# A change to a kernel

A Trainium2 kernel in raw Bass. Each change is traced through the code before it is run; then its result is given, and at the end why.

## The inputs

From the reference program:

~~~python
D_MODEL = 1024
BATCH = 1
SEQ = 256
DEPTH = 2
DEC_BATCH = 1
DEC_SEQ = 1024
PAST_LEN = 256
GRID_W = 64
N_EVEN = (DEPTH + 1) // 2
N_ODD = DEPTH // 2
A_WIDTH = D_MODEL // 2
A_GROUPS = 4
A_GROUP_DIM = A_WIDTH // A_GROUPS
CHUNK = 128
B_HEADS = 4
B_DK = (D_MODEL // 2) // B_HEADS
B_DV = (D_MODEL // 2) // B_HEADS
RET_CHUNK = 128
ROPE_BASE = 10000.0
ROPE_PAIRS_AXIS = B_DK // 4
POOL_WINDOWS = (2, 4, 8, 16)
POOL_GROUPS = len(POOL_WINDOWS)
POOL_DIM = D_MODEL // POOL_GROUPS
D_FF = 4 * D_MODEL
EPS = 1e-6
QK_W = B_HEADS * B_DK
V_W = B_HEADS * B_DV
IN_SPLITS = (A_WIDTH, 2 * A_WIDTH, 2 * A_WIDTH + QK_W, 2 * A_WIDTH + 2 * QK_W,
             2 * A_WIDTH + 2 * QK_W + V_W, 2 * A_WIDTH + 2 * QK_W + 2 * V_W)
IN_WIDTH = 2 * A_WIDTH + 2 * QK_W + 3 * V_W
OUT_WIDTH = A_WIDTH + V_W
kernel_name = "hybrid_gmlp_retention_pool_diffusion_step"
_drawn_inputs = setup_inputs
def setup_inputs(seed: int = 0) -> dict:
    key = jax.random.key(seed)
    ks = jax.random.split(key, 24)
    f32 = jnp.float32
    nrm = lambda k, shape, s: jax.random.normal(k, shape, f32) * s
    gammas = 1.0 - 2.0 ** (-5.0 - jnp.arange(B_HEADS, dtype=f32))
    decay_base = jnp.log(-jnp.log(gammas))
    return {
        "x_prompt": nrm(ks[0], (BATCH, SEQ, D_MODEL), 1.0),
        "x_sample": nrm(ks[1], (DEC_BATCH, DEC_SEQ, D_MODEL), 1.0),
        "state_ret": nrm(ks[2], (DEC_BATCH, N_EVEN, 2, B_HEADS, B_DK, B_DV), 0.5),
        "c": nrm(ks[3], (DEC_BATCH, D_MODEL), 1.0),
        "c_ctx": nrm(ks[4], (D_MODEL,), 1.0),
        "ada_w": nrm(ks[5], (DEPTH, D_MODEL, 6 * D_MODEL), 0.5 * D_MODEL ** -0.5),
        "ada_b": nrm(ks[6], (DEPTH, 6 * D_MODEL), 0.01),
        "norm_mix": 1.0 + nrm(ks[7], (DEPTH, D_MODEL), 0.05),
        "norm_mlp": 1.0 + nrm(ks[8], (DEPTH, D_MODEL), 0.05),
        "mlp_w1": nrm(ks[9], (DEPTH, D_MODEL, D_FF), D_MODEL ** -0.5),
        "mlp_w2": nrm(ks[10], (DEPTH, D_FF, D_MODEL), D_FF ** -0.5),
        "ev_w_in": nrm(ks[11], (N_EVEN, D_MODEL, IN_WIDTH), D_MODEL ** -0.5),
        "ev_w_s": nrm(ks[12], (N_EVEN, A_GROUPS, CHUNK, CHUNK), CHUNK ** -0.5),
        "ev_b_s": 1.0 + nrm(ks[13], (N_EVEN, A_GROUPS, CHUNK), 0.1),
        "ev_vnorm": 1.0 + nrm(ks[14], (N_EVEN, A_GROUPS, A_GROUP_DIM), 0.05),
        "ev_decay": decay_base[None, None, :] + nrm(ks[15], (N_EVEN, 2, B_HEADS), 0.1),
        "ev_w_out": nrm(ks[16], (N_EVEN, OUT_WIDTH, D_MODEL), OUT_WIDTH ** -0.5),
        "od_w_pool": nrm(ks[17], (N_ODD, POOL_GROUPS, POOL_DIM, POOL_DIM), POOL_DIM ** -0.5),
        "od_pool_scale": 1.0 + nrm(ks[18], (N_ODD, D_MODEL), 0.1),
        "final_norm": 1.0 + nrm(ks[19], (D_MODEL,), 0.05),
    }
def setup_inputs(seed=0):
    import zlib
    import numpy as np
    out = dict(_drawn_inputs(seed))
    spreads = {}
    factors = {'ev_b_s': 3.946,
     'ev_vnorm': 7.988,
     'state_ret': 2.749,
     'norm_mlp': 2.959,
     'od_pool_scale': 3.259}
    for name, (base, spread) in spreads.items():
        noise = np.random.default_rng([zlib.crc32(name.encode()), seed]).standard_normal(out[name].shape)
        drawn = base * np.exp(spread * noise) if base else spread * noise
        out[name] = __import__('jax').numpy.asarray(drawn.astype(out[name].dtype))
    for name, factor in factors.items():
        out[name] = (out[name] * factor).astype(out[name].dtype)
    return out
~~~

## The kernel

This version passes the check below. Parts that the changes do not touch are left out, as marked.

~~~python
import numpy as np
import concourse.bass as bass
from concourse import mybir
F32 = mybir.dt.float32
F32R = mybir.dt.float32r
ALU = mybir.AluOpType
ACT = mybir.ActivationFunctionType
P = 128
D = 1024
DT = D // P
SAMPLE, PROMPT = 1024, 256
T = SAMPLE + PROMPT
# ... lines 13 to 16 left out
F = 4096
UC = 256
NCH = F // UC
HT = UC // P
NMOD = 6 * DT
# ... lines 22 to 25 left out
TB = [(0, 512, 1), (512, 512, 1), (1024, 256, 0)]
NTB = len(TB)
# ... lines 28 to 41 left out
IN_GROUPS = [NT if tok else NTB * HT for _, _, _, tok in IN_UNITS]
# ... lines 43 to 45 left out
ADA_BATCH = NMOD // NCH
ADA_IN_UNITS = {0: 0, 3: 1, 4: 2, 5: 3, 6: 4, 7: 5, 8: 6, 9: 7}
ADA_IN = ADA_BATCH * len(ADA_IN_UNITS)
ADA_L0 = NMOD - 2 * DT
ADA_OUT_TILES = [range(n, min(n + ADA_BATCH, ADA_L0)) for n in range(ADA_IN, ADA_L0, ADA_BATCH)]
# ... lines 51 to 53 left out
OUT_TOTAL_AT = {8: 0, 14: 1, 19: 2}
# ... lines 55 to 58 left out
BATCHES_IN = len(ADA_IN_UNITS)
BATCHES_L0 = BATCHES_IN + len(ADA_OUT_TILES)
# ... lines 61 to 63 left out
END_BLOCKS = (2, 0, 1)
BY_END = [(t, d) for t in END_BLOCKS for d in range(DT)]
BY_OUT = BY_PAIR[:PAIRS * (N_OUT - 1)] + [(t, DT - HT + f) for t in END_BLOCKS for f in range(HT)]
FIRST_TILE = [0, 2, 6, NT]
# ... lines 68 to 171 left out
def after(eng, sem, n):
    if isinstance(n, int) and n <= 0:
        return
    eng.wait_ge(sem, n)
def build(nc, ctx, x_prompt, x_sample, state_ret, c, c_ctx, ada_w, ada_b, norm_mix, norm_mlp, mlp_w1, mlp_w2,
# ... lines 177 to 185 left out
    X = at("X", A_X, [P, DT, T])
# ... lines 187 to 195 left out
    ada_two = {4: X[:, :, 512:1024], 0: hL_f[:, :, 512:1024], 6: at("ada0_m", A_M, [P, DT, 2 * UC])[:, :, :], 2: hH_f[:, :, 512:1024]}
# ... lines 197 to 259 left out
    ident = csm[:, 0:P]
    edges = csm[:, P + 2:P + 66].rearrange("p (g s e) -> p g s e", g=4, s=2)
    vec = small("vec", [P, 68])
    adab = small("adab", [P, 2 * NMOD])
    sc2 = small("sc2", [P, DT, 2])
    mod = small("mod", [P, 2, NMOD, 2])
# ... lines 266 to 279 left out
    ones = small("ones", [P, P])
    r_b = [at(f"relu{i}", A_AD + 3 + 2 * i, [P, 512]) for i in range(3)]
    G_KB = {"G1": (A_X, A_X + 8), "G2": (A_X + 16, A_X + 24), "G3": (A_X + 32, A_M), "G4": (A_M + 8, A_M + 16)}
    gH = {g: at(f"{g}H", a, [P, HD, 512], F32R) for g, (a, _) in G_KB.items()}
    gL = {g: at(f"{g}L", b, [P, HD, 512], F32R) for g, (_, b) in G_KB.items()}
    gF = {g: at(f"{g}F", b, [P, HD, 512]) for g, (_, b) in G_KB.items()}
# ... lines 286 to 291 left out
    qsH = [at(f"qsH{c}", a, [P, 4, 512], F32R) for c, (a, _) in enumerate(SUM_KB)]
    qsL = [at(f"qsL{c}", b, [P, 4, 512], F32R) for c, (_, b) in enumerate(SUM_KB)]
    qsF = [at(f"qsF{c}", b, [P, 4, 512]) for c, (_, b) in enumerate(SUM_KB)]
# ... lines 295 to 299 left out
    ada_st = [at("ada_st_in", A_AD, [P, DT, ADA_BATCH * P]), at("ada_st_mlp", A_E, [P, DT, ADA_BATCH * P])]
    ada_acc = [at("ada_acc_in", A_V + 8, [P, ADA_BATCH, 2, P]), at("ada_acc_mlp", A_AD, [P, ADA_BATCH, 2, P])]
    kx = [at(f"kx{i}", A_V + 4 * i, [P, 2, HEADS, P]) for i in range(2)]
    gt = [at(f"gt{i}", A_V + 4 * i, [P, 2, 2, UC]) for i in range(2)]
    S = [[at("SF0", A_AD, [P, HEADS, P]), at("SF1", A_AD + 2, [P, HEADS, P])],
         [at("SB0", A_M + 18, [P, HEADS, P]), at("SB1", A_V + 8, [P, HEADS, P])]]
    state_slot = [at(f"state_slot{n}", (A_L + 4 * (n - 2) if n < 7 else A_H), [P, 2, HEADS, P]) for n in range(2, SLOT_END)]
    assert base + off[0] * KB <= nc.sbuf_usable_end, (base + off[0] * KB, nc.sbuf_usable_end)
# ... lines 308 to 314 stand in the diff
    g_dram = nc.dram_tensor("gate_spill", [4, P, NT, UC], F32, kind="Internal").ap()
    m_dram = nc.dram_tensor("mid_spill", [NSUP, len(PIECES), P, 2, 512], F32, kind="Internal").ap()
    ada_v = [ada_w[l].rearrange("(k p) f -> p k f", p=P) for l in range(2)]
    win_v = ev_w_in[0].rearrange("(k p) f -> p k f", p=P)
# ... lines 319 to 336 left out
    w_raw, w_hi, w_lo, a_raw, a_acc, a_mm = sem("w_raw"), sem("w_hi"), sem("w_lo"), sem("a_raw"), sem("a_acc"), sem("a_mm")
    a_col = sem("a_col")
# ... lines 339 to 342 left out
    sp_mm, t_ok, a_ok, a_hi, a_lo, a_spilled = (sem("sp_mm"), sem("t_ok"), sem("a_ok"), sem("a_hi"), sem("a_lo"),
# ... lines 344 to 377 left out
    def cols(tb):
        t0, w, _ = TB[tb]
        return slice(t0, t0 + w)
# ... lines 381 to 386 left out
    def pair_pass(out, w_hi_ap, w_lo_ap, m_hi_ap, m_lo_ap, first, last, weights_moving=False, chained=False):
        if weights_moving:
            terms = ((m_hi_ap, w_hi_ap), (m_hi_ap, w_lo_ap), (m_lo_ap, w_hi_ap))
        else:
            terms = ((w_hi_ap, m_hi_ap), (w_hi_ap, m_lo_ap), (w_lo_ap, m_hi_ap))
# ... lines 392 to 397 stand in the diff
    ROW_BANK = bank[6]
    NTH = {1: 0, 2: 1, 3: 2}
    STAT = {1: 3, 2: 9, 3: 6}
    MLP_NTH = {1: 0, 3: 1}
# ... lines 402 to 444 left out
    def sum_full(s, i, c):
        return s4[:, :] if isinstance(s, int) and s == 0 and (i, c) == (4, 0) else qsF[c][:, i - 1, :]
    def rows_of(m, i):
        return m[:, :].rearrange("p (k n) -> p k n", k=HT)[:, :, 512 * i:512 * (i + 1)]
    def slot_free(U):
# ... lines 450 to 455 left out
        if U == U_POOL:
            return (m1_mm[0], NTB * HT * NCH)
        if U == U_POOL + 1:
            return (m2_mm[0], products(0, NCH))
# ... lines 460 to 462 left out
    def _(sp):
# ... lines 464 to 483 left out
        def ada_load(batch, pr, l, col, tiles=ADA_BATCH):
            after(sp, a_acc, ADA_OPS * batch)
            sp.dma_start(ada_st[pr][:, :, 0:tiles * P], ada_v[l][:, :, bass.ds(col, tiles * P)]).then_inc(a_raw, 16)
# ... lines 487 to 500 left out
        for tb in range(NTB):
# ... lines 502 to 506 left out
            sp.dma_start(x_dram[:, :, cols(tb)], X[:, :, cols(tb)]).then_inc(x_spilled, 16)
        for v in range(N_IN):
# ... lines 509 to 511 left out
            if v in ADA_IN_UNITS:
                b = ADA_IN_UNITS[v]
                ada_load(b, 0, 0, (2 * DT + ADA_BATCH * b) * P)
# ... lines 515 to 536 left out
            if v == 10:
                sp.wait_ge(a_acc, ADA_OPS * BATCHES_IN)
# ... lines 539 to 593 left out
        for tb in range(NTB):
            sp.wait_ge(sc_mm, min(4 * (tb + 1), NT))
            sp.wait_ge(qd_ok, 2 * min(4 * (tb + 1), NT))
            sp.dma_start(X[:, :, cols(tb)], x_dram[:, :, cols(tb)]).then_inc(x_back[tb], 16)
# ... lines 598 to 633 left out
        def first_stores(s, c):
# ... lines 635 to 641 left out
            elif c == 0:
                sp.wait_ge(w_lo, U_ONE + NCH)
                sp.wait_ge(q_add, 4 * (NCH - PLAIN))
# ... lines 645 to 657 left out
        for i in range(2):
            sp.dma_start(x_dram[:, HD * i:HD * (i + 1), :], X[:, HD * i:HD * (i + 1), :]).then_inc(x_kept, 16)
# ... lines 660 to 675 left out
        for p, ds, signal in (("5", slice(0, 3), x_kept), ("6", slice(3, 4), x_kept), ("7", slice(4, 6), x_again),
# ... lines 677 to 681 left out
            sp.dma_start(X[:, ds, :], x_dram[:, ds, :]).then_inc(signal, 16)
# ... lines 683 to 686 left out
        for name in PIECES:
            sp.wait_ge(*out_done(name, (NCH if name in ("B11", "B21", "B22", "p", "T1") else NCH - 2)))
# ... lines 689 to 713 left out
    def _(act):
# ... lines 715 to 736 left out
        def evict_last(d):
            act.wait_ge(xt_mm, 2 * DT + d + 1)
            nc.scalar.activation(X[:, d, cols(2)], x_bank(2, d)[:, 0:PROMPT], ACT.Copy).then_inc(xt_act, 1)
# ... lines 740 to 760 left out
        act.dma_start(ada_rows[0:2 * NMOD, :], ada_b.rearrange("l (k p) -> (l k) p", p=P)).then_inc(const_in, 16)
# ... lines 762 to 806 left out
        G, gates = 0, 0
        for ui, (kind, half, _, tok) in enumerate(IN_UNITS):
            for g in range(IN_GROUPS[ui]):
# ... lines 810 to 825 left out
                act.wait_ge(in_mm, G // HT * HT + HT if ui == 0 else G + 1)
# ... lines 827 to 864 left out
                if kind in ("gf", "gb") and g % (NT // 2) == NT // 2 - 1:
                    act.wait_ge(in_ev, G)
# ... lines 867 to 904 left out
        def tile_sd(q, nth):
            c, j0, j1 = STAT[q], FIRST_TILE[nth], FIRST_TILE[nth + 1]
            act.wait_ge(n_sq, NT * NTH[q] + j1)
            nc.scalar.activation(ysum[:, j0:j1, c + 1], ysum[:, j0:j1, c], ACT.Sqrt, bias=eps_t[:, :], scale=1.0 / D).then_inc(n_sd, 1)
# ... lines 909 to 921 left out
        def pooled_hi(n):
            nth, g = UNITS[n]
            w, cond = TB[END_BLOCKS[nth]][1:]
            for f in range(HT):
# ... lines 926 to 928 left out
                nc.scalar.activation(pF[:, f, 0:w], bank[2 + f][:, 0:w], ACT.Identity, scale=gain[2][:, d, cond:cond + 1],
                                     bias=zt[:, d, cond:cond + 1]).then_inc(p_full, 1)
# ... lines 931 to 947 left out
        def mlp(l, ch, first=False, last=False):
# ... lines 949 to 983 left out
        def mlp_fast(l, ch):
# ... lines 985 to 993 left out
            def high(name, src=None):
                hi, _, full = hidden(name)
# ... lines 996 to 1102 left out
        def first_pass(s, c):
# ... lines 1104 to 1121 left out
            act.wait_ge(m_dve, d0 if isinstance(s, int) and c == 1 else d0 - 2)
# ... lines 1123 to 1143 left out
        def second_pass(s, plain=False):
            act.wait_ge(m2_mm[1], PER2 * s) if not isinstance(s, int) or s > 0 else act.wait_ge(m_mm, first_mm(NCH - 1) + 9)
# ... lines 1146 to 1192 left out
        act.wait_ge(m_mm, first_mm(NCH - 1) + M_AT["4"])
# ... lines 1194 to 1197 left out
        act.wait_ge(m_mm, first_mm(NCH - 1) + M_AT["3"])
# ... lines 1199 to 1217 left out
    def _(pool):
# ... lines 1219 to 1223 left out
        nc.gpsimd.memset(ones[:, :], 1.0).then_inc(fill_ok, 1)
# ... lines 1225 to 1232 left out
        for ui, (kind, half, _, tok) in enumerate(IN_UNITS):
# ... lines 1234 to 1260 left out
        for k in range(NT + 2):
# ... lines 1262 to 1267 left out
            if n >= 0:
# ... lines 1269 to 1274 left out
                nc.gpsimd.tensor_tensor(y0, y0, y1, ALU.add).then_inc(b_ok, 1)
# ... lines 1276 to 1279 left out
        def band_tables():
# ... lines 1281 to 1291 left out
            for i, c0 in enumerate((PADW, P)):
                nc.gpsimd.tensor_tensor(bandE[i][:, :, :], bandT[:, :, c0:c0 + PADW], edges[:, :, i, :], ALU.mult).then_inc(band_step, 1)
            pool.wait_ge(band_step, 15)
            nc.gpsimd.tensor_tensor(bandM[:, :, PADW:PADW + P], bandT[:, :, PADW:PADW + P],
                                    ident.unsqueeze(1).to_broadcast([P, 4, P]), ALU.subtract).then_inc(band_step, 1)
            for i, c0 in enumerate((0, P - PADW)):
                nc.gpsimd.tensor_tensor(bandE[i][:, :, :], bandE[i][:, :, :],
                                        ident[:, c0:c0 + PADW].unsqueeze(1).to_broadcast([P, 4, PADW]), ALU.subtract).then_inc(band_step, 1)
# ... lines 1300 to 1303 left out
            for i, c0 in enumerate((0, P)):
                nc.gpsimd.tensor_copy(bandS[i][:, :, c0:c0 + PADW], bandE[i][:, :, :]).then_inc(band_step, 1)
# ... lines 1306 to 1311 left out
        def mlp(l, ch, first=False, last=False):
# ... lines 1313 to 1317 left out
        def mlp_fast(l, ch):
# ... lines 1319 to 1323 left out
            nc.gpsimd.tensor_tensor(s1, a21, a22, ALU.add).then_inc(s_add[l], 1)
# ... lines 1325 to 1338 left out
        mlp(0, NCH - 1, last=True)
# ... lines 1340 to 1345 left out
        def quarter_add(full, tb, d, k):
            pool.wait_ge(h_lo, GRP * 3 if tb == 1 else GRP * 2 + DT + d + 1)
            nc.gpsimd.tensor_tensor(full[:, k, :], h_part(3, 0, d, tb).bitcast(F32), h_part(3, 1, d, tb).bitcast(F32),
                                    ALU.add).then_inc(g_add, 1)
# ... lines 1350 to 1353 left out
        def next_sums(ch, c, m0=None):
# ... lines 1355 to 1361 left out
            nc.gpsimd.tensor_tensor(f1, a21, a22, ALU.add).then_inc(q_add, 1)
# ... lines 1363 to 1374 left out
        def first_pass(s, c):
            ch = 2 * s + c
            sum1_lo(ch, 4)
            if not (isinstance(s, int) and c == 1):
# ... lines 1379 to 1384 left out
        def sum2(s, i, cs=range(2)):
            for c in cs:
# ... lines 1387 to 1390 left out
                a, b, op = {1: (a21, a22, ALU.add), 2: (f[0], a11, ALU.subtract), 3: (a11, a21, ALU.subtract),
# ... lines 1392 to 1400 left out
        def second_pass(s, plain=False):
            if not isinstance(s, int) or s > 0:
# ... lines 1403 to 1436 left out
        for i, p in ((1, "5"), (2, "6"), (3, "7")):
            pool.wait_ge(m_mm, first_mm(NCH - 1) + M_AT[p])
# ... lines 1439 to 1455 left out
    def _(dve):
        V = nc.vector
# ... lines 1458 to 1460 left out
            V.reciprocal(ysum[:, n0:n1, 2], ysum[:, n0:n1, 1]).then_inc(rstd_ok, 1)
        def gains(q):
            l, m = q // 2, q % 2
            v0 = (32 if m else 16) + DT * l
# ... lines 1465 to 1476 stand in the diff
            V.tensor_copy(X[:, d, cols(tb)], x_bank(tb, d)[:, 0:TB[tb][1]]).then_inc(xt_ev, 1)
        def pair_mods(p):
            dve.wait_ge(row_mm, p + 1)
            js = slice(2 * p, 2 * p + 2)
            V.tensor_tensor(mod[:, 0, 0:2 * DT, :].rearrange("p (s j) c -> p s j c", s=2)[:, :, js, :],
                            ADA_BANK[:, 0:4 * DT].rearrange("p (s j c) -> p s j c", s=2, c=2)[:, :, js, :],
                            adab[:, 0:2 * DT].rearrange("p (s j) -> p s j", s=2)[:, :, js].unsqueeze(3).to_broadcast([P, 2, 2, 2]),
                            ALU.add).then_inc(pair_mod if p < 3 else mod_ok, 1)
            dve.wait_ge(pair_mod, p + 1) if p < 3 else dve.wait_ge(mod_ok, 1)
            V.scalar_tensor_tensor(out=gain[0][:, js, :], in0=mod[:, 0, DT + 2 * p:DT + 2 * p + 2, :], scalar=1.0,
                                   in1=vec[:, 16 + 2 * p:18 + 2 * p].unsqueeze(2).to_broadcast([P, 2, 2]),
                                   op0=ALU.add, op1=ALU.mult).then_inc(pair_gain if p < 3 else gain_ok, 1)
            dve.wait_ge(pair_gain, p + 1) if p < 3 else dve.wait_ge(gain_ok, 1)
        def modulated(tb, d):
            w, cond = TB[tb][1:]
# ... lines 1492 to 1498 left out
            V.scalar_tensor_tensor(out=hs_b[i % 2][:, 0:w], in0=X[:, d, cols(tb)], scalar=gain[0][:, d, cond:cond + 1],
                                   in1=x_row(tb)[:, 0:w], op0=ALU.mult, op1=ALU.mult).then_inc(hs_ok, 1)
        def lower(tb, d):
            w, cond = TB[tb][1:]
            i = DT * tb + d
            dve.wait_ge(h_hi, i + 1)
            V.scalar_tensor_tensor(out=hL[:, d, cols(tb)], in0=hs_b[i % 2][:, 0:w], scalar=shift(0, d, cond),
# ... lines 1506 to 1517 stand in the diff
                acc = ada_acc[pr][:, 0:tiles, cond, :]
                src = ada_st[pr][:, k, 0:tiles * P].rearrange("p (j n) -> p j n", j=tiles)
                if k == 0:
                    V.tensor_scalar(acc, src, sc2[:, k, cond:cond + 1], None, ALU.mult).then_inc(a_acc, 1)
                else:
                    dve.wait_ge(a_acc, ADA_OPS * batch + i - 1)
                    V.scalar_tensor_tensor(out=acc, in0=src, scalar=sc2[:, k, cond:cond + 1], in1=acc,
                                           op0=ALU.mult, op1=ALU.add).then_inc(a_acc, 1)
        def update(mm, n, ev, src, gate_ap, t, d, own=None):
# ... lines 1527 to 1529 left out
            V.scalar_tensor_tensor(out=X[:, d, cols(t)], in0=src[:, 0:TB[t][1]], scalar=gate_ap, in1=X[:, d, cols(t)],
                                   op0=ALU.mult, op1=ALU.add).then_inc(ev, 1)
        def summed_unit(unit, done, first, k0, k1):
            for k in range(k0, k1):
                dve.wait_ge(ada0_in[ada0_half(unit, k)], 16)
                for c in range(2):
# ... lines 1536 to 1538 left out
                    else:
                        dve.wait_ge(done, first + 2 * k + c - 1)
                        V.scalar_tensor_tensor(out=ada_sum[unit][:, c, :], in0=ada0(unit)[:, k, :], scalar=sc2[:, k, c:c + 1],
                                               in1=ada_sum[unit][:, c, :], op0=ALU.mult, op1=ALU.add).then_inc(done, 1)
        for d in range(DT):
            x_evict(0, d)
            if d == VEC_AT:
# ... lines 1546 to 1548 left out
                V.tensor_copy(adab[:, :], bank[4][:, 0:2 * NMOD]).then_inc(vec_ev, 1)
# ... lines 1550 to 1611 left out
        for half in range(HT):
            ui = 3 + half
            b = ADA_IN_UNITS[ui]
            for g6 in range(NTB * HT):
                i, tb = NTB * HT * half + g6, g6 // HT
                g, w = HT * half + g6 % HT, TB[tb][1]
# ... lines 1618 to 1620 left out
                V.scalar_tensor_tensor(out=ga[i % 2][:, 0:w].rearrange("p (c i) -> p c i", **chunks),
# ... lines 1622 to 1624 left out
                                       op0=ALU.mult, op1=ALU.add).then_inc(t_ok, 1)
                dve.wait_ge(t_ok, i + 1)
                dve.wait_ge(in_ev, IN_CUM[ui] + g6 + 1)
# ... lines 1628 to 1631 left out
        for hd in range(2 * HEADS):
            dve.wait_ge(swap_in[hd % 2], 32 * (hd // 2 + 1))
            V.tensor_tensor(swap[hd % 2][:, :], swap[hd % 2][:, :], rope[:, 1, :], ALU.mult).then_inc(rot_s, 1)
            dve.wait_ge(rot_s, hd + 1)
            dve.wait_ge(rot_c, hd + 1)
            V.tensor_tensor(qk[:, hd, 0:SAMPLE], qk[:, hd, 0:SAMPLE], swap[hd % 2][:, :], ALU.add).then_inc(rot_ok, 1)
# ... lines 1638 to 1645 stand in the diff
        for j, st in enumerate(ADVANCE):
            for d in range(2):
                dve.wait_ge(kt_mm, 2 * j + d + 1)
                after(dve, kv_mm, 2 * (j - 2) + d + 1)
                V.tensor_tensor(kx[j % 2][:, d, :, :], bank[4 + d][:, :].rearrange("p (h e) -> p h e", h=HEADS),
                                kd[:, 4 * d:4 * d + 4].unsqueeze(2).to_broadcast([P, HEADS, P]), ALU.mult).then_inc(kx_ok, 1)
            for d in range(2):
# ... lines 1653 to 1658 left out
                for h in range(HEADS):
                    e = V.scalar_tensor_tensor(out=dst[:, h, :], in0=src[:, h, :], scalar=cd[:, 4 * d + h:4 * d + h + 1],
                                               in1=bank[6 + d][:, h * P:(h + 1) * P], op0=ALU.mult, op1=ALU.add)
# ... lines 1662 to 1704 left out
        def tile_rs(q, nth):
            c, j0, j1 = STAT[q], FIRST_TILE[nth], FIRST_TILE[nth + 1]
            dve.wait_ge(n_sd, NTB * MLP_NTH[q] + nth + 1)
            V.reciprocal(ysum[:, j0:j1, c + 2], ysum[:, j0:j1, c + 1]).then_inc(n_rs, 1)
        def norm_scaled(q, nth, d):
            tb, i = END_BLOCKS[nth], DT * nth + d
            w, cond = TB[tb][1:]
            dve.wait_ge(n_row, NTB * MLP_NTH[q] + nth + 1)
            after(dve, h_lo, GRP * TURN[q] + i - 1 if i > 1 else 0)
            V.scalar_tensor_tensor(out=XG[q][i % 2][:, 0:w], in0=X[:, d, cols(tb)], scalar=gain[q][:, d, cond:cond + 1],
                                   in1=ROW_BANK[:, 0:w], op0=ALU.mult, op1=ALU.mult).then_inc(n_xg, 1)
        def norm_lower(q, nth, d):
            tb, i = END_BLOCKS[nth], DT * nth + d
            dve.wait_ge(h_hi, GRP * TURN[q] + i + 1)
            V.scalar_tensor_tensor(out=h_part(q, 1, d, tb), in0=XG[q][i % 2][:, 0:TB[tb][1]], scalar=shift(q, d, TB[tb][2]),
                                   in1=h_part(q, 0, d, tb).bitcast(F32), op0=ALU.add, op1=ALU.subtract).then_inc(h_lo, 1)
# ... lines 1721 to 1746 left out
        def out_update(i):
# ... lines 1748 to 1750 left out
            update(out_mm, i + 1, out_ev, bank[OUT_BANK[i]], mod[:, 0, 2 * DT + d, TB[t][2]:TB[t][2] + 1], t, d)
        for i in range(PAIRS * (N_OUT - 1)):
            out_update(i)
            if i in ADA_OUT_AT:
                b, part = ADA_OUT_AT[i]
                ada_part(BATCHES_IN + b, 1, part, 4, len(ADA_OUT_TILES[b]))
# ... lines 1757 to 1759 left out
        for nth in range(NTB):
# ... lines 1761 to 1765 left out
                if (nth, d) == (0, 4):
                    out_update(PAIRS * N_OUT - 3)
                if (nth, d) == (1, 2):
                    out_update(PAIRS * N_OUT - 1)
# ... lines 1770 to 1777 stand in the diff
            V.reciprocal(ysum[:, j, 2:3], ysum[:, j, 1:2]).then_inc(yt_rstd, 1)
            if j == 0:
                dve.wait_ge(fin_in, 16)
            dve.wait_ge(yt_rstd, j + 1)
# ... lines 1782 to 1793 stand in the diff
            gains(2)
            V.tensor_tensor(gpool[:, :, :], mod[:, 1, 2 * DT:3 * DT, :], vec[:, 56:56 + DT].unsqueeze(2).to_broadcast([P, DT, 2]),
                            ALU.mult).then_inc(gain_ok, 1)
            gains(3)
            dve.wait_ge(band_mm, 1)
            for g in range(len(WINDOWS)):
                z = V.tensor_tensor(zt[:, HT * g:HT * (g + 1), :], mod[:, 1, HT * g:HT * (g + 1), :],
                                    ADA_BANK[:, BAND_COL + 2 * g:BAND_COL + 2 * g + 2].unsqueeze(1).to_broadcast([P, HT, 2]), ALU.mult)
            z.then_inc(gain_ok, 1)
            dve.wait_ge(gain_ok, 6)
        def mlp(l, ch, first=False, last=False):
# ... lines 1805 to 1811 left out
            for g in range(NTB * HT):
# ... lines 1813 to 1819 left out
                if l == 0 and g >= 2 and not first:
                    ada_part(BATCHES_L0 + ch, 1, g - 2, 4)
            hidden_lo(NTB * HT - 1)
            for i, (t, d) in enumerate(BY_END if first or last else BY_BLOCK):
                n = products(l, ch) + i
                update(m2_mm[l], n + 1, m2_ev[l], bank[2 + i % 4], mod[:, l, 5 * DT + d, TB[t][2]:TB[t][2] + 1], t, d,
                       (m2_ev[l], products(l, ch) if last else n + 1 - GRP))
                if l == 0 and first and i in ADA_FIRST_AT:
                    ada_part(BATCHES_L0, 1, ADA_FIRST_AT[i], 4)
# ... lines 1829 to 1841 left out
        def mlp_fast(l, ch):
# ... lines 1843 to 1850 left out
            def evict(n):
                t, d = FAST_TILE[n]
                own = earlier(FAST_TILE, n)
                update(m2_mm[l], p0 + n + 1, m2_ev[l], bank[FAST_BANK[n]], mod[:, l, 5 * DT + d, TB[t][2]:TB[t][2] + 1], t, d,
                       (m2_ev[l], p0 + own + 1))
            def ada(part):
                if l == 0:
                    ada_part(BATCHES_L0 + ch, 1, part, 4)
# ... lines 1859 to 1900 left out
        with dve.Fori(1, NCH - 1) as ch:
            mlp_fast(0, ch)
        mlp(0, NCH - 1, last=True)
# ... lines 1904 to 1927 left out
        def quarters():
# ... lines 1929 to 1936 left out
            for k in range(HD):
                dve.wait_ge(g_full, HD + k + 1)
                V.tensor_tensor(g2[:, k, :], g3[:, k, :], full00[:, k, :], ALU.add).then_inc(g_full, 1)
        def quarter_four(part):
            g2, g4 = gF["G2"], gF["G4"]
            for k in range(HD):
# ... lines 1943 to 1945 left out
                else:
                    V.tensor_tensor(g4[:, k, :], g4[:, k, :], h_part(3, 1, HD + k, 0).bitcast(F32), ALU.add).then_inc(g_full, 1)
# ... lines 1948 to 1967 left out
        def first_pass(s, c):
            ch = 2 * s + c
            m0, a0, d0 = first_mm(ch), first_act(ch), first_dve(ch)
            def total(name, buf, src, p, copy):
                dve.wait_ge(m_mm, m0 + M_AT[p])
                dve.wait_ge(m_act, a0 + A_AT[copy])
                V.tensor_tensor(buf[:, :], buf[:, :], src[:, :], ALU.add).then_inc(m_dve, 1)
# ... lines 1975 to 1984 left out
            if isinstance(s, int) and c == 1:
# ... lines 1986 to 1989 left out
            if not isinstance(s, int):
# ... lines 1991 to 1996 left out
        def second_pass(s, plain=False):
            for p in SEQ2:
                t, d0 = SECOND_TO[p]
                own, back = SAME_TILE[p]
                for d in range(HD):
                    if isinstance(s, int) and s == 0 and own != p and back == 1 or isinstance(s, int) and s == 0 and own == p:
# ... lines 2003 to 2010 left out
                    update(m2_mm[1], at2(s, p, d), m2_ev[1], bank[b], mod[:, 1, 5 * DT + d0 + d, TB[t][2]:TB[t][2] + 1], t, d0 + d,
                           before)
                for name, ahead in (LOW_FIRST if isinstance(s, int) and s == 0 else LOW_AFTER).get(p, ()):
# ... lines 2014 to 2039 left out
        for i, (t, d) in enumerate(BY_LAST):
            update(m2_mm[1], M2_END + i + 1, m2_ev[1], bank[LAST_BANK[i % 4]], mod[:, 1, 5 * DT + d, TB[t][2]:TB[t][2] + 1], t, d,
                   (m2_ev[1], M2_END))
            for j in END_DVE_AT.get(i, ()):
# ... lines 2044 to 2056 stand in the diff
            if tb == 1 and d < 2:
                pe.wait_ge(row_ok, 4)
            elif tb == 2 and d >= 2:
                pe.wait_ge(xt_act, d - 1)
            else:
                after(pe, xt_ev, same + 1)
            for n in range(TB[tb][1] // P):
                mm = nc.tensor.transpose(x_bank(tb, d)[:, n * P:(n + 1) * P], xtok[tb][:, n, d * P:(d + 1) * P], ident)
            mm.then_inc(xt_mm, 1)
        def mod_columns(p):
            pe.wait_ge(row_ok, p + 1)
            for i in range(4):
                j = DT * (1 - i // 2) + 2 * p + i % 2
                mm = nc.tensor.transpose(ADA_BANK[:, 2 * j:2 * j + 2], mod_rows[0:2, 512 * (p % 2) + P * i:512 * (p % 2) + P * (i + 1)],
                                         ident[0:2, 0:2])
            mm.then_inc(row_mm, 1)
        def token_scale(tb):
# ... lines 2074 to 2077 left out
            for n in range(TB[tb][1] // P):
                mm = nc.tensor.matmul(x_row(tb)[:, n * P:(n + 1) * P], ysum[:, n0 + n, 2:3].to_broadcast([P, P]), ident,
# ... lines 2080 to 2083 left out
        for d in range(DT):
            x_transposes(0, d)
            if d == VEC_AT:
                pe.wait_ge(const_in, 16 * 9)
                nc.tensor.transpose(bank[5][:, 0:68], rows[0:68, :], ident[0:68, 0:68]).then_inc(vec_mm, 1)
                nc.tensor.transpose(bank[4][:, 0:2 * NMOD], ada_rows[0:2 * NMOD, :],
                                    ident[0:2 * NMOD, 0:2 * NMOD]).then_inc(vec_mm, 1)
# ... lines 2091 to 2111 left out
        token_scale(0)
        ada_unit(1, 0)
        ada_summed(5, sum5_acc, SUM5_BASE)
        ada_unit(6, 1)
# ... lines 2116 to 2130 stand in the diff
                mm.then_inc(kt_mm, 1)
        def state_values(st):
            j = ADVANCE.index(st)
            for d in range(2):
# ... lines 2135 to 2143 left out
        G = 0
        for ui, (kind, half, _, tok) in enumerate(IN_UNITS):
            pe.wait_ge(w_lo, ui + 1)
            wH, wL = (r[ui % 2][:, :].rearrange("p (k n) -> p k n", k=DT) for r in (ringH, ringL))
            if ui == 0:
                for tb in range(NTB):
                    for k in range(DT):
                        pe.wait_ge(h_lo, DT * tb + k + 1)
                        for g in range(TB[tb][0] // P, (TB[tb][0] + TB[tb][1]) // P):
                            if k == 0:
                                after(pe, in_ev, HT * (g // HT) - 6)
                            ts = slice(g * P, (g + 1) * P)
# ... lines 2156 to 2165 left out
                G = IN_GROUPS[0]
            for g in range(IN_GROUPS[ui] if ui > 0 else 0):
                tb = (0 if g < 4 else 1 if g < 8 else 2) if tok else g // HT
                after(pe, in_ev, G - 2 if G == IN_GROUPS[0] + 2 else G - 3)
                for k in range(DT):
                    if tok:
                        ts = slice(g * P, (g + 1) * P)
                        mm = pair_pass(bank[G % 4][:, 0:UC], wH[:, k, :], wL[:, k, :], hH[:, k, ts], hL[:, k, ts],
                                       k == 0, k == DT - 1, weights_moving=True)
                    else:
                        fs = slice((g % HT) * P, (g % HT + 1) * P)
                        mm = pair_pass(bank[G % 4][:, 0:TB[tb][1]], wH[:, k, fs], wL[:, k, fs], hH[:, k, cols(tb)],
                                       hL[:, k, cols(tb)], k == 0, k == DT - 1)
                mm.then_inc(in_mm, 1)
                G += 1
                if kind == "u":
                    i = NTB * HT * half + g
                    if i == 0:
# ... lines 2184 to 2189 stand in the diff
                        mm = nc.tensor.matmul(bank[4 + i % N_SP][:, n * P:(n + 1) * P], vtok[:, ch, gg * P:(gg + 1) * P],
# ... lines 2191 to 2203 stand in the diff
                    mm = nc.tensor.transpose(WS_BANK[:, g * P:(g + 1) * P], ws_raw[:, g, :], ident)
                mm.then_inc(ws_mm, 1)
        def out_product(G):
            u, g = divmod(G, NTB * HT)
            U = U_OUT + u
            wH, wL = (r[U % 2][:, :].rearrange("p (k n) -> p k n", k=DT) for r in (ringH, ringL))
            tb, fs = BY_OUT[G][0], slice((g % HT) * P, (g % HT + 1) * P)
# ... lines 2211 to 2214 left out
            after(pe, out_ev, 1 + max([i for i in range(G) if OUT_BANK[i] == OUT_BANK[G]], default=-1))
            if G < 2:
                pe.wait_ge(pt_ok, 2 * NT)
            elif G < 4:
                pe.wait_ge(yn_ok, 2 * (NT - 2) + G - 1)
            order = [4, 5, 6, 7, 0, 1, 2, 3]
            for n, k in enumerate(order):
                if G == 0 and k == 0:
                    pe.wait_ge(a_back, 16 * 2 * HEADS)
                mm = pair_pass(bank[OUT_BANK[G]][:, 0:TB[tb][1]], wH[:, k, fs], wL[:, k, fs], hH[:, k, cols(tb)],
# ... lines 2225 to 2227 left out
                norm_step(1, OUT_HOOKS.get((G, n)))
        def tile_in(q, j):
            n = END_TILES[j]
            for d in range(DT):
                mm = nc.tensor.transpose(tile_pair(q, j)[:, d * P:(d + 1) * P], X[:, d, n * P:(n + 1) * P], ident)
            mm.then_inc(n_mm, 1)
        def norm_step(q, step):
# ... lines 2235 to 2247 left out
            else:
                pe.wait_ge(n_rs, NTB * MLP_NTH[q] + j + 1)
                after(pe, n_xg, GRP * MLP_NTH[q] + DT * j)
                j0, j1, c = FIRST_TILE[j], FIRST_TILE[j + 1], STAT[q] + 2
                for i in range(j0, j1):
                    mm = nc.tensor.matmul(ROW_BANK[:, (i - j0) * P:(i - j0 + 1) * P],
                                          ysum[:, i, c:c + 1].to_broadcast([P, P]), ident, start=True, stop=True)
                mm.then_inc(n_row, 1)
        def pool_tile(j):
            nth = sum(1 for f in FIRST_TILE[1:] if f <= j)
            pe.wait_ge(m2_ev[0], products(0, NCH - 1) + DT * (nth + 1))
# ... lines 2259 to 2261 left out
            else:
                pe.wait_ge(gain_ok, 6) if j else pe.wait_ge(relu_ok[0], NTB * HT * NCH)
            tile_in(2, j)
        pe.wait_ge(in_ev, G)
        pe.wait_ge(s_ok, 2 * len(ADVANCE))
        for k in range(NT + 3):
# ... lines 2268 to 2292 left out
            if 0 <= m < NT:
                pe.wait_ge(b_ok, m + 1)
                after(pe, b_lo, m - 1)
                for h in range(HEADS):
                    mm = nc.tensor.transpose(bank[6 + m % 2][:, h * P:(h + 1) * P], yn[m % 2][:, 0, h, :], ident)
                mm.then_inc(bt_mm, 1)
            if NT - 3 <= m < NT - 1:
                out_product(m - NT + 3)
        for G in range(2, N_OUT * NTB * HT):
# ... lines 2302 to 2316 stand in the diff
        def tokens(j):
            n = LAST_TILES[j]
            pe.wait_ge(m2_ev[1], END_NEED[j])
            for i in range(j):
                if END_PAIR[i] == END_PAIR[j] and END_PAIR[j] not in END_PAIR[i + 1:j]:
                    pe.wait_ge(yt_ok, i + 1)
            for d in range(DT):
                mm = nc.tensor.transpose(pair[END_PAIR[j]][:, d * P:(d + 1) * P], X[:, d, n * P:(n + 1) * P], ident)
            mm.then_inc(yt_mm, 1)
        def mlp(l, ch, first=False, last=False):
# ... lines 2327 to 2355 left out
            for nth, tb in enumerate(blocks):
                pe.wait_ge(mid_lo[l], halves(l, ch) + HT * (nth + 1))
                for d in range(DT):
# ... lines 2359 to 2364 left out
                    if l == 0 and last:
                        if i == 14:
                            ada_of_chunk(ch, 1)
                        if i == 11:
                            ada_of_chunk(ch, 0)
                            pe.wait_ge(band_ok, 1)
                            for g in range(len(WINDOWS)):
                                mm = nc.tensor.matmul(ADA_BANK[:, BAND_COL + 2 * g:BAND_COL + 2 * g + 2], ones[:, :],
# ... lines 2373 to 2379 left out
        def mlp_fast(l, ch):
# ... lines 2381 to 2388 left out
            def second_product(n):
# ... lines 2390 to 2395 left out
                mH, mL, _ = hidden(m_name)
                pair_pass(bank[FAST_BANK[n]][:, :], wH, wL, mH, mL, p not in CHAIN, True, chained=True).then_inc(m2_mm[l], 1)
            def prompt_product(n):
# ... lines 2399 to 2401 left out
                for k in range(HT):
                    wH, wL = weight(l, f"A{1 + d // HD}{k + 1}", d % HD)
                    mH, mL, _ = hidden(f"p{k}")
# ... lines 2405 to 2437 left out
        with pe.Fori(1, NCH - 1) as ch:
            mlp_fast(0, ch)
        mlp(0, NCH - 1, last=True)
        pe.wait_ge(w_lo, U_POOL + 1)
        wH, wL = (r[U_POOL % 2][:, :].rearrange("p (k n) -> p k n", k=DT) for r in (ringH, ringL))
        def pool_band(n):
            nth, g = UNITS[n]
            tb = END_BLOCKS[nth]
            t0, w, _ = TB[tb]
            pe.wait_ge(t_lo, (2, 7, NT)[nth])
            for f in range(HT):
                d = HT * g + f
                out = bank[2 + f]
                if n == 0:
                    pe.wait_ge(m2_ev[0], products(0, NCH - 1) + 22)
# ... lines 2453 to 2472 left out
        def pool_product(n):
# ... lines 2474 to 2476 left out
            if n == 0:
                pe.wait_ge(m2_ev[0], products(0, NCH))
# ... lines 2479 to 2550 left out
        def second_pass(s):
            for p in SEQ2:
                same, back = SAME_BANK[p]
                b0 = 0 if p in ("1", "6", "7", "4") else HD
                for c in range(2):
# ... lines 2556 to 2566 left out
                    for d in range(HD):
                        if c == 0 and back == 1 and isinstance(s, int) and s == 0:
                            if p == "1" and d == 0:
                                pe.wait_ge(m_act, first_act(NCH - 1) + A_AT["B21r"])
                            if p == "1" and d == 2:
                                pe.wait_ge(m_dve, first_dve(NCH - 1) + D_AT["s12"])
# ... lines 2573 to 2659 left out
~~~

## The check

Each version is built for the chip and then run in the instruction-level simulator with its race detector on. The run must end, and the outputs must be finite and agree with the reference within bounds. A version can fail by a data race, a semaphore race, a deadlock, NaN or inf, wrong values, a read of memory that it has not written, or a refusal by the build. The simulator fills memory that was never written with NaN and refuses most reads of bytes that still belong to an earlier tile.

## Change 1, to the kernel above

~~~diff
--- before.py
+++ after.py
@@ -308,7 +308,7 @@
     pair = [nc.alloc_psum_tensor(f"bank{i}", [P, 1024], F32) for i in range(4)]
     bank = [pair[i // 2][:, 512 * (i % 2):512 * (i % 2 + 1)] for i in range(8)]
     ADA_BANK, WS_BANK = bank[7], bank[6]
-    ADA_COL0 = 4 * DT
+    ADA_SECOND = bank[5]
     x_dram = nc.dram_tensor("x_spill", [P, DT, T], F32, kind="Internal").ap()
     a_dram = nc.dram_tensor("a_spill", [2, P, HEADS, T], F32, kind="Internal").ap()
     s_dram = nc.dram_tensor("state_spill", [2, NT, P, HEADS * P], F32, kind="Internal").ap()
@@ -392,6 +392,13 @@
         for n, (a, b) in enumerate(terms):
             mm = nc.tensor.matmul(out, a, b, start=first and n == 0, stop=last and n == 2, skip_group_check=chained)
         return mm
+    def ada_tiles(b):
+        return (2 * DT + ADA_BATCH * b, ADA_BATCH) if b < BATCHES_IN else (2 * DT + ADA_OUT_TILES[b - BATCHES_IN][0],
+                                                                          len(ADA_OUT_TILES[b - BATCHES_IN]))
+    def ada_turned(tiles, cond):
+        if 2 * tiles * P <= 512:
+            return ADA_BANK[:, cond * tiles * P:(cond + 1) * tiles * P]
+        return (ADA_BANK, ADA_SECOND)[cond][:, 0:tiles * P]
     TURN = {0: 0, 1: 1, 3: 2}
     def shift(q, d, cond):
         return mod[:, q // 2, 3 * DT * (q % 2) + d, cond:cond + 1]
@@ -1465,12 +1472,19 @@
             V.scalar_tensor_tensor(out=gain[q][:, :, :], in0=mod[:, l, 3 * DT * m + DT:3 * DT * m + 2 * DT, :], scalar=1.0,
                                    in1=vec[:, v0:v0 + DT].unsqueeze(2).to_broadcast([P, DT, 2]),
                                    op0=ALU.add, op1=ALU.mult).then_inc(gain_ok, 1)
-        def mods(l, j0, j1, col, nth, copies=2):
-            V.tensor_tensor(mod[:, l, j0:j1, :],
-                            ADA_BANK[:, col:col + 2 * copies * (j1 - j0)].rearrange("p (j c r) -> p j c r", c=2, r=copies)[:, :, :, 0],
+        def mods(l, j0, j1, nth):
+            dve.wait_ge(a_col, 2 * (BATCHES_IN if nth == 2 else BATCHES_L0))
+            V.tensor_tensor(mod[:, l, j0:j1, :], mod[:, l, j0:j1, :],
                             adab[:, NMOD * l + j0:NMOD * l + j1].unsqueeze(2).to_broadcast([P, j1 - j0, 2]),
                             ALU.add).then_inc(mod_ok, 1)
             dve.wait_ge(mod_ok, nth)
+        def batch_columns(b):
+            j0, tiles = ada_tiles(b)
+            for cond in range(2):
+                dve.wait_ge(a_mm, 2 * b + cond + 1)
+                V.tensor_reduce(out=mod[:, 0, j0:j0 + tiles, cond],
+                                in_=ada_turned(tiles, cond).rearrange("p (j n) -> p j n", j=tiles),
+                                op=ALU.add, axis=mybir.AxisListType.X).then_inc(a_col, 1)
         def x_evict(tb, d):
             i = DT * tb + d
             dve.wait_ge(xt_mm, i + 1)
@@ -1506,12 +1520,11 @@
                                    in1=hH[:, d, cols(tb)].bitcast(F32), op0=ALU.add, op1=ALU.subtract).then_inc(h_lo, 1)
         def ada_part(batch, pr, part, parts, tiles=ADA_BATCH):
             if part == 0:
+                if isinstance(batch, int) and 0 < batch < BATCHES_L0 and batch != BATCHES_IN:
+                    batch_columns(batch - 1)
                 dve.wait_ge(a_raw, 16 * (batch + 1))
-                if isinstance(batch, int) and batch <= BATCHES_L0:
-                    after(dve, a_mm, batch)
-                else:
-                    dve.wait_ge(a_mm, 2 * batch - BATCHES_L0)
-                    dve.wait_ge(a_col, 2 * batch - 2 * BATCHES_L0)
+                after(dve, a_mm, 2 * batch)
+                after(dve, a_col, 2 * batch)
             per = ADA_OPS // parts
             for i in range(per * part, per * (part + 1)):
                 k, cond = divmod(i, 2)
@@ -1638,8 +1651,8 @@
             if hd % 2 == 1:
                 ada_batch(3 + hd // 2)
         ada_batch(BATCHES_IN - 1)
-        dve.wait_ge(a_mm, BATCHES_IN)
-        mods(0, 2 * DT, 5 * DT, ADA_COL0, 2)
+        batch_columns(BATCHES_IN - 1)
+        mods(0, 2 * DT, 5 * DT, 2)
         gains(1)
         dve.wait_ge(dec_tab, 5)
         dve.wait_ge(state_in, 32)
@@ -1770,8 +1783,8 @@
             norm_lower(1, nth, DT - 1)
             if nth == 0:
                 out_update(PAIRS * N_OUT - 2)
-        dve.wait_ge(a_mm, BATCHES_L0)
-        mods(0, 5 * DT, NMOD, ADA_COL0 + 4 * 3 * DT, 3)
+        batch_columns(BATCHES_L0 - 1)
+        mods(0, 5 * DT, NMOD, 3)
         def finish(j):
             n = LAST_TILES[j]
             dve.wait_ge(yt_sd, j + 1)
@@ -1782,12 +1795,12 @@
             V.scalar_tensor_tensor(out=ytok[n][:, :], in0=pair[END_PAIR[j]][:, :], scalar=ysum[:, j, 2:3], in1=fin[:, :],
                                    op0=ALU.mult, op1=ALU.mult).then_inc(yt_ok, 1)
         def ada_columns(ch, cond):
-            dve.wait_ge(a_mm, BATCHES_L0 + 2 * ch + cond + 1)
+            dve.wait_ge(a_mm, 2 * BATCHES_L0 + 2 * ch + cond + 1)
             js = slice(ADA_BATCH * ch, ADA_BATCH * (ch + 1)) if isinstance(ch, int) else bass.ds(ADA_BATCH * ch, ADA_BATCH)
             V.tensor_reduce(out=mod[:, 1, js, cond], in_=ADA_BANK[:, 0:ADA_BATCH * P].rearrange("p (j n) -> p j n", j=ADA_BATCH),
                             op=ALU.add, axis=mybir.AxisListType.X).then_inc(a_col, 1)
         def pool_mods():
-            dve.wait_ge(a_col, 2 * NCH)
+            dve.wait_ge(a_col, 2 * BATCHES_L0 + 2 * NCH)
             V.tensor_tensor(mod[:, 1, :, :], mod[:, 1, :, :], adab[:, NMOD:2 * NMOD].unsqueeze(2).to_broadcast([P, NMOD, 2]),
                             ALU.add).then_inc(mod_ok, 1)
             dve.wait_ge(mod_ok, 4)
@@ -2044,13 +2057,14 @@
                 finish(j)
     @block.tensor
     def _(pe):
-        def ada_total(batch, tiles, pr, col):
+        def ada_total(batch, pr):
             pe.wait_ge(a_acc, ADA_OPS * (batch + 1))
-            for j in range(tiles):
-                for i in range(2):
-                    mm = nc.tensor.matmul(ADA_BANK[:, col(4 * j + 2 * i)], ada_acc[pr][:, j, i, :], ones[:, 0:2], start=True,
-                                          stop=True)
-            mm.then_inc(a_mm, 1)
+            after(pe, a_col, 2 * batch)
+            _, tiles = ada_tiles(batch)
+            for cond in range(2):
+                for j in range(tiles):
+                    mm = nc.tensor.transpose(ada_turned(tiles, cond)[:, j * P:(j + 1) * P], ada_acc[pr][:, j, cond, :], ident)
+                mm.then_inc(a_mm, 1)
         def x_transposes(tb, d):
             pe.wait_ge(x_loaded[tb], 16)
             same = DT * tb + d - (4 if tb == 0 else 2)
@@ -2116,15 +2130,13 @@
         ada_unit(2)
         ada_unit(3, 2)
         ada_summed(7, sum7_acc, SUM7_BASE)
-        def ada_in_total(b):
-            c0 = ADA_COL0 + 4 * ADA_BATCH * b
-            ada_total(b, ADA_BATCH, 0, lambda i: slice(c0 + i, c0 + i + 2))
         def state_keys(st):
             j = ADVANCE.index(st)
             for d in range(2):
                 n = RSTEPS[st][d]
                 if j == 0:
                     pe.wait_ge(rot_ok, 2 * HEADS)
+                    pe.wait_ge(a_col, 2 * BATCHES_IN)
                 after(pe, kx_ok, 2 * (j - 1) + d + 1)
                 for h in range(HEADS):
                     mm = nc.tensor.transpose(bank[4 + d][:, h * P:(h + 1) * P], qk[:, HEADS + h, n * P:(n + 1) * P], ident)
@@ -2184,6 +2196,8 @@
                         pe.wait_ge(v_norm, NT)
                         pe.wait_ge(ws_ev, 1)
                     after(pe, t_ok, i + 1 - N_SP)
+                    if g == 1:
+                        pe.wait_ge(a_col, 2 * (half + 1))
                     for n in range(TB[tb][1] // P):
                         ch = TB[tb][0] // P + n
                         gg = HT * half + g % HT
@@ -2191,13 +2205,16 @@
                                               wsT[:, gg, :], start=True, stop=True)
                     mm.then_inc(sp_mm, 1)
                     if half == 1 and g == 0:
-                        ada_in_total(ADA_IN_UNITS[ui - 1])
+                        pe.wait_ge(t_ok, i - 1)
+                        ada_total(ADA_IN_UNITS[ui - 1], 0)
                 if ui in R_UNITS and g % 2 == 1 and g // 2 < len(R_UNITS[ui]) and R_UNITS[ui][g // 2] in ADVANCE:
                     state_keys(R_UNITS[ui][g // 2])
                 if ui in R_UNITS and g % 2 == 0 and g > 0 and g // 2 - 1 < len(R_UNITS[ui]) and R_UNITS[ui][g // 2 - 1] in ADVANCE:
                     state_values(R_UNITS[ui][g // 2 - 1])
             if ui - 1 in ADA_IN_UNITS and not (kind == "u" and half == 1):
-                ada_in_total(ADA_IN_UNITS[ui - 1])
+                if ui == 5:
+                    pe.wait_ge(t_ok, 2 * NTB * HT - 1)
+                ada_total(ADA_IN_UNITS[ui - 1], 0)
             if ui == 1:
                 pe.wait_ge(ws_in, 32)
                 for g in range(4):
@@ -2302,15 +2319,13 @@
             if G > 2:
                 out_product(G)
             if G in OUT_TOTAL_AT:
-                b = OUT_TOTAL_AT[G]
-                c1 = ADA_COL0 + 4 * ADA_OUT_TILES[b][0]
-                ada_total(BATCHES_IN + b, len(ADA_OUT_TILES[b]), 1, lambda i: slice(c1 + i, c1 + i + 2))
+                ada_total(BATCHES_IN + OUT_TOTAL_AT[G], 1)
         def ada_of_chunk(ch, cond):
             if cond == 0:
                 pe.wait_ge(a_acc, ADA_OPS * (BATCHES_L0 + ch + 1))
                 pe.wait_ge(mod_ok, 3)
             else:
-                pe.wait_ge(a_col, 2 * ch + 1)
+                pe.wait_ge(a_col, 2 * BATCHES_L0 + 2 * ch + 1)
             for j in range(ADA_BATCH):
                 mm = nc.tensor.transpose(ADA_BANK[:, j * P:(j + 1) * P], ada_acc[1][:, j, cond, :], ident)
             mm.then_inc(a_mm, 1)
~~~

### Trace

1. The diff, hunk by hunk.
- Constants: `ADA_COL0` goes; `ADA_SECOND = bank[5]` arrives.
- New helpers `ada_tiles(b)` and `ada_turned(tiles, cond)`: bank 7, or banks 7 and 5.
- Vector: `mods` now adds `adab` in place in `mod` after a wait on `a_col`. New `batch_columns(b)` reduces PSUM into `mod` and adds 2 to `a_col`.
- `ada_part`: calls `batch_columns(batch - 1)`; waits become `a_mm` and `a_col` at `2 * batch`.
- Two `mods` callers gain explicit `batch_columns(7)` and `batch_columns(10)`.
- Vector, `ada_columns` and `pool_mods`: counts now start from `2 * BATCHES_L0`.
- Tensor: `ada_total` uses transposes by `ident`, two `a_mm` increments per batch. `state_keys` waits on `a_col`. The "u" units get waits on `a_col` and `t_ok`. The `ada_total` call sites and `ada_of_chunk` counts are adjusted.

2. Numbers. NMOD = 48, NCH = 16, ADA_BATCH = 3, BATCHES_IN = 8. ADA_L0 = 32, so the out batches are tiles 24-26, 27-29 and 30-31, and BATCHES_L0 = 11. `ada_tiles`: b=0 gives (16,3), b=7 (37,3), b=8 (40,3), b=9 (43,3), b=10 (46,2). Columns 16 to 47 of layer 0 are each written once, and `mods` covers 16-39 and 40-47. Each added column therefore has a prior write under the name `mod`.

3. Legality. A transposed fp32 tile is 128 columns, so three take 1536 bytes, inside one bank. With two tiles, 2·2·128 = 512 columns fill bank 7 exactly. The reduction reads one PSUM input along the free axis, which the Trainium skill's PSUM page allows VectorE, and writes fp32 to SBUF. `ada_columns` has the same operand shapes. `ones` remains for the band matmul. Nothing is refused.

4. Semaphore counts. `a_mm`: batch b leaves 2b+2; layer 0 ends at 22. Chunk ch, cond waits `2 * BATCHES_L0 + 2 * ch + cond + 1`: 23 first, 54 last. `a_col`: 22 after layer 0, and `pool_mods` waits 22+32 = 54. `ada_of_chunk` cond 1 waits 22+2ch+1, the first reduction of that chunk. In the loop, batch = 11+ch gives `a_mm` 22+2ch, where the old expression 2·batch−11 gave 11+2ch; the shift of 11 is the extra increment per layer-0 batch. The counts agree.

5. Is each batch reduced once? `ada_part` reduces batch−1 for batches 1-7 and 9-10. Batch 8 is skipped because `batch_columns(BATCHES_IN - 1)` runs earlier, and batch 11 fails `batch < BATCHES_L0` because batch 10 is explicit. Yes.

6. Can `ada_acc` be overwritten under a transpose? `after(dve, a_mm, 2 * batch)` requires both halves of batch−1 before part 0. Can PSUM be overwritten before reduction? `after(pe, a_col, 2 * batch)` stands before the transposes. Both close.

7. Bank conflict inside one batch. For three tiles, cond 0 is in bank 7 and cond 1 in bank 5, so VectorE may read 7 while TensorE fills 5. For batch 10 both halves share bank 7, and VectorE waits only `a_mm` 21 before its first read, while cond 1 may still be writing. Does anything else order them? TensorE issues `ada_total(10)` after out product 19. VectorE reaches `batch_columns(10)` after `out_update(PAIRS * N_OUT - 1)`, which waits `out_mm` 24, signalled by a later matmul. The Trainium skill's TensorE page says MATMULs complete in program order. The suspicion closes by that wait.

8. Bank 5 against the "u" products in `bank[4 + i % N_SP]`. N_SP is not printed. The `ws_ev` wait before i=0 fits use of WS_BANK, hence three banks 4, 5, 6.
- Batch 0 sits in bank 5 until i=1; at `g == 1`, half 0, the wait is `a_col` 2.
- Half 1: i=6 is in bank 4, the last bank-5 product is i=4, and `t_ok` 5 covers it. i=7 in bank 5 waits `a_col` 4.
- After ui=5's products: the last bank-5 product is i=10, and `t_ok` 11 covers it.
All close with N_SP = 3.

9. Could `g == 1` deadlock? TensorE waits for `batch_columns(0)` (half 0) and `batch_columns(1)` (half 1), each in part 0 of the batch that VectorE runs in the unit. If part 0 comes at g6 = 0, VectorE needs, of TensorE's work in the unit, only product i = 6·half and the product behind the first eviction, both already issued, and batch 1's transposes precede g=1. If part 0 came after the product of g6 = 1 it would hang. The call stands in lines left out (1618-1620 or 1628-1631). The printed lines do not place it; the earlier total at half 1, g = 0 fits part 0 early.

10. Later in-units. Batch 3's reduction of batch 2 needs `a_mm` 6, given at the end of ui=5; `ada_total(2)` needs `a_acc` 48 from half 1. VectorE previously waited for the same total through `a_mm`, so the chain of dependence is unchanged through batch 7 at ui=10.

11. `state_keys` waits `a_col` 16 before writing banks 4 and 5. Would it precede `ada_total(7)`? `kx` is made by VectorE only after its wait on batch 7's total, and the state values follow the keys by one group in the same unit. An R unit before ui=11 would already have stopped the passing version if the values wait for `kx`, as their data requires. The wait thus closes, and it also protects bank 7 from the `bank[6 + d]` products.

12. First use of banks 7 and 5, at the end of ui=1. Columns 0-31 of bank 7 were read by `pair_mods`, before VectorE could form the last `h_lo` values that ui=0 waited for. Unit 0's `after(pe, in_ev, HT * (g // HT) - 6)` fits four banks, and later groups use `bank[G % 4]`. No pending reader of bank 5 appears.

13. Out phase: batches 8 and 9 use bank 5 after products 8 and 14. OUT_BANK is left out. Only G<4 carries a first-use wait: G 0-1 on `pt_ok`, G 2-3 on `yn_ok` of the next-to-last tile, which fits four rotating banks with the last tile's pair free. Whether that pair holds bank 5 is not printed. The norm steps for the prompt block need product 19's update, so they follow `ada_total(10)` and its wait `a_col` 20, after which bank 5 is drained.

14. Weighing. The printed counts, shapes and bank orders all close. The riskiest new access is the transpose into bank 5; in the in-phase it is closed by the `t_ok` and `a_col` waits. The remaining risk is a race in bank 5 through OUT_BANK or a hang over the unseen place of part 0. No printed line leads to either, so a pass is forecast.

Verdict before the run: it passes the check (chance of passing: 73 in 100).

### Result

The version passed the check. It also gave the right result on a Trainium2 chip.

## Why change 1 passed

A near version failed with a data race:

~~~text
PsumBankConflict: PSUM bank conflict (core 0): PE WRITE(bank2) and the earlier DVE READ(bank2) both use PSUM bank 5, partitions 0-31, and nothing orders them: the earlier instruction is DVE instruction #253 and engine PE is only synchronized with DVE instructions through #249.
Prior Instruction I-3971 : DVE TensorReduce wait:S[a_mm]>=2 out=[dt.float32@mod_165_set+33:[[192, 128], [2, 3]]] in=[dt.float32@bank2_set+512:[[1024, 128], [128, 3], [1, 128]]] op=AluOpType.add axis=AxisListType.X  update:S[a_col]++1
[cut]
~~~

From that version to this one:

~~~diff
--- before.py
+++ after.py
@@ -2137,4 +2137,5 @@
                 if j == 0:
                     pe.wait_ge(rot_ok, 2 * HEADS)
+                    pe.wait_ge(a_col, 2 * BATCHES_IN)
                 after(pe, kx_ok, 2 * (j - 1) + d + 1)
                 for h in range(HEADS):
@@ -2196,6 +2197,6 @@
                         pe.wait_ge(ws_ev, 1)
                     after(pe, t_ok, i + 1 - N_SP)
-                    if half == 1 and g == 1:
-                        pe.wait_ge(a_col, 2 * (ADA_IN_UNITS[ui - 1] + 1))
+                    if g == 1:
+                        pe.wait_ge(a_col, 2 * (half + 1))
                     for n in range(TB[tb][1] // P):
                         ch = TB[tb][0] // P + n
~~~

The easiest place to break is bank 5, which `ADA_SECOND = bank[5]` gives to the second half of each three-tile batch of layer 0 although the "u" products `bank[4 + i % N_SP]` also use it. Batch 0 is transposed at the end of the unit `ui == 1` and reduced by VectorE only inside the first "u" unit. Product i = 1 of that unit writes bank 5 (taking N_SP as 3, which is not printed). `after(pe, t_ok, i + 1 - N_SP)` gives -1 there and waits for nothing. The protection is `if g == 1:` with `pe.wait_ge(a_col, 2 * (half + 1))`: 2 in half 0 and 4 in half 1.

The near version had `if half == 1 and g == 1:`, so half 0 had no wait. Its message names a TensorReduce waiting on `a_mm` >= 2, reading `bank2_set+512` and writing `mod` at +33. That is bank 5, tile 16, cond 1, the second half of batch 0. The cut message does not name the PE write; product i = 1 is the likely one. In half 1 the near wait was also 4, since `ADA_IN_UNITS[3]` is 1.

The rule is in the message: a PE write and a DVE read of one bank and quadrant need an order. The Trainium skill's PSUM page states the same hazard.

The trace in hindsight. The forecast was right. Step 8 decided it: "at `g == 1`, half 0, the wait is `a_col` 2" is exactly the wait whose absence broke the near version. Recounted: 22 increments for layer 0, 54 at the end, `t_ok` 5 and 11, `a_mm` 21 and `out_mm` 24 all agree with the code. Step 8 rested on an inferred N_SP of 3, step 9 on the unseen place of part 0, and step 13 on the unprinted OUT_BANK. The pass settles the hang doubted in step 9 and, for the simulator, the out-phase race doubted in step 13. The chip run gave the right result, which by itself does not prove that ordering.

To carry over. When a change parks results in a PSUM bank that another product loop rotates through, check the first product into that bank in every unit of that loop for a wait on the reader, because an `after` on the loop's own earlier readers need not cover it, and an `after` with a count of zero or less waits for nothing.
